# A change to a kernel

A Trainium2 kernel in raw Bass. Each change is traced through the code before it is run; then its result is given, and at the end why.

## The inputs

From the reference program:

~~~python
D_MODEL = 2048
BATCH = 1
SEQ = 256
DEPTH = 2
N_EVEN = (DEPTH + 1) // 2
N_ODD = DEPTH // 2
N_MEM = 256
ROPE_THETA = 500000.0
ROT_FRAC = 4
EPS = 1e-6
Q_BLOCK = 128
MLA_HEADS = 8
MLA_Q_RANK = 512
MLA_KV_RANK = 256
MLA_NOPE = 128
MLA_ROPE = 64
MLA_V = 128
MOBA_HEADS = 8
MOBA_DH = 128
MOBA_BLOCK = 256
MOBA_TOPK = 3
MOBA_QCHUNK = 32
SWA_HEADS = 16
SWA_KV_HEADS = 2
SWA_DH = 64
SWA_WINDOW = 128
DIL_HEADS = 6
DIL_DH = 128
DIL_PATTERNS = ((128, 1), (512, 4), (2048, 16))
MEM_HEADS = 4
MEM_DH = 128
MEMQ_W = MEM_HEADS * MEM_DH
EVEN_VW = MLA_HEADS * MLA_V + MOBA_HEADS * MOBA_DH + MEMQ_W
EVEN_SPLITS = (MLA_Q_RANK, MLA_KV_RANK, MLA_ROPE, 3 * MOBA_HEADS * MOBA_DH, MEMQ_W, EVEN_VW)
EVEN_IN = sum(EVEN_SPLITS)
ODD_VW = SWA_HEADS * SWA_DH + DIL_HEADS * DIL_DH + MEMQ_W
ODD_SPLITS = ((SWA_HEADS + 2 * SWA_KV_HEADS) * SWA_DH, 3 * DIL_HEADS * DIL_DH, MEMQ_W, ODD_VW)
ODD_IN = sum(ODD_SPLITS)
GRID_W = 64
CTX_LEN = 256
N_MIXERS = 2
N_LRU = (DEPTH + 1) // 2
def setup_inputs(seed=0):
    out = dict(first_inputs(seed))
    for name, value in second_inputs(seed + 1).items():
        if name != "x":
            out[name + "_2"] = value
    return out
def setup_inputs(seed=0):
    import zlib
    import numpy as np
    out = dict(_drawn_inputs(seed))
    spreads = {}
    factors = {'ev_norm_g': 8.0,
     'ev_q_norm_g': 8.0,
     'ev_kv_norm_g': 8.0,
     'ev_mem_norm_g': 8.0,
     'od_norm_g': 8.0,
     'od_sinks': 33.362,
     'od_mem_norm_g': 8.0,
     'final_norm_g': 2.807,
     'lru_conv_b_2': 3.117,
     'lru_gate_b_2': 25.695,
     'att_q_norm_2': 8.0,
     'att_k_norm_2': 8.0,
     'att_lambda_2': 6.981,
     'att_subln_2': 4.822}
    for name, (base, spread) in spreads.items():
        noise = np.random.default_rng([zlib.crc32(name.encode()), seed]).standard_normal(out[name].shape)
        drawn = base * np.exp(spread * noise) if base else spread * noise
        out[name] = __import__('jax').numpy.asarray(drawn.astype(out[name].dtype))
    for name, factor in factors.items():
        out[name] = (out[name] * factor).astype(out[name].dtype)
    return out
~~~

## The kernel

This version passes the check below. Parts that the changes do not touch are left out, as marked.

~~~python
import math
from contextlib import ExitStack
import numpy as np
import concourse.bass as bass
from concourse import mybir
F32 = mybir.dt.float32
F32R = mybir.dt.float32r
ACT = mybir.ActivationFunctionType
ALU = mybir.AluOpType
AX = mybir.AxisListType.X
P = 128
SEQ = 256
D = 2048
KT = D // P
TT = SEQ // P
EPS = 1e-6
NEG = -1e30
MLA_HEADS, MLA_QR, MLA_KVR, NOPE, ROPE, MLA_DV = 8, 512, 256, 128, 64, 128
# ... lines 19 to 22 left out
EV_CKV = MLA_QR
EV_KPE = EV_CKV + MLA_KVR
EV_LAT = EV_KPE + ROPE
# ... lines 26 to 40 left out
OD_IN = OD_GATE + OD_VW
EV_QA = EV_QKV
EV_KVA = EV_QA + MLA_HEADS * (NOPE + ROPE)
ATT_HEADS, ATT_DH = 16, 64
GROUPS = 4
LRU_C = 8.0
LAM_INIT = 0.8 - 0.6 * math.exp(-0.3 * 1)
CHUNK = 512
SLOTS = 8
HIS = 4
UNIT = 2 * CHUNK
# ... lines 52 to 104 left out
    for _name, _, _n in _tile:
# ... lines 106 to 114 left out
    def s_at(self, tt, kt=0):
# ... lines 116 to 145 left out
        for _ in range(places.count(k)):
# ... lines 147 to 161 left out
EV_PRE, OD_PRE = (6, 11), (0, 2)
EV_FILL, OD_FILL = (0, 2, 4, 9, 1, 3, 5, 10, 7), (1, 9, 3, 4, 5, 6, 10, 11, 7)
# ... lines 164 to 208 left out
for _stage, _n in (("od_out", 36), ("lru_in", 64), ("lru_out", 40), ("att_in", 128), ("att_out", 32)):
    _queue([(_stage, u) for u in range(_n)])
POS = {unit: at for at, unit in enumerate(RING)}
assert len(POS) == len(RING)
# ... lines 213 to 219 stand in the diff
    SPLIT_BEFORE.append(sum(_made))
    if _name == "mod":
        LO_BY.append(None)
# ... lines 223 to 226 left out
SPLIT_UNITS = [U for U, by in enumerate(LO_BY) if by is not None]
# ... lines 228 to 239 left out
EVICTED = ([(stage, c) for stage in ("mkv0", "mkv1", "ev_a") for c in range(2)] + [("ev_b", c) for c in EV_PRE + EV_FILL]
# ... lines 241 to 252 left out
LAST_OF = {multiplied(*chunk) - 1: chunk for chunk in EVICTED}
# ... lines 254 to 284 left out
YT = [("ev", p, 4 + j % 4) for j, p in enumerate((8, 9))] + [("ev", p, 2 + p % 2) for p in (4, 5, 6, 7)] + [("ev", p, 6 + p % 2) for p in range(4)] \
    + [("od", p, (0, 4, 5, 2, 4, 5, 2, 4, 5)[p]) for p in range(9)]
YT_AT = {(layer, p): j for j, (layer, p, _) in enumerate(YT)}
# ... lines 288 to 294 stand in the diff
    with ctx:
        def sb(name, shape, dtype=F32, owner=ctx):
            return owner.enter_context(nc.sbuf_tensor(name, shape, dtype))
        def sem(name):
            return ctx.enter_context(nc.semaphore(name))
        PS = ctx.enter_context(nc.psum_tensor("ps", [P, 8, CHUNK], F32))
        X = sb("x_res", [P, TT, D])
# ... lines 302 to 305 left out
        MODT = sb("mod_t", [P, 2, 48, 2])
        BC = sb("bcast", [P, 272])
        ST = sb("stats", [P, 9, 4])
        HS = sb("head_stats", [P, 2, 16])
        SC = sb("scalars", [P, 512])
# ... lines 311 to 326 left out
        BUF = sb("second_block", [P, 17536])
        FTH = sb("features_hi", [P, KT, 2 * SEQ], F32R)
        FTL = sb("features_lo", [P, KT, 2 * SEQ], F32R)
# ... lines 330 to 350 left out
        ident = const("ident")
        SUBG, QG, KG, SINK = BC[:, 0:128], BC[:, 128:192], BC[:, 192:256], BC[:, 256:272]
        MKV = MKVB[:].rearrange("p (l t c) -> p l t c", l=2, t=TT)
        HE = HB[:, 0:TT * EV_W].rearrange("p (t c) -> p t c", c=EV_W)
        HO = HB[:, 0:TT * OD_IN].rearrange("p (t c) -> p t c", c=OD_IN)
        MEMX = MEMB[:].rearrange("p (t d) -> p t d", t=TT)
        GR = GRB[:].rearrange("p (v c) -> p v c", c=P)
        HQ = AR[:, 0:TT * EV_LAT].rearrange("p (t c) -> p t c", c=EV_LAT)
# ... lines 359 to 367 left out
        S = a_s.rearrange("p (a c) -> p a c", a=2)
# ... lines 369 to 371 left out
        NM, LS, RL, ES, SN = (HS[:, :, j:j + 2] for j in (0, 2, 4, 6, 8))
        XN, CN, CX = (BUF[:, j * TT * D:(j + 1) * TT * D].rearrange("p (t d) -> p t d", t=TT) for j in range(3))
        FG = BUF[:, 12288:12288 + D]
        TMP_B = BUF[:, 14336:16384].rearrange("p (j c) -> p j c", j=4)
# ... lines 376 to 390 left out
        MSC = SC[:, 440:504]
        G_LAT, G_CTX, G_ATT = BUF[:, 12288:14336], BUF[:, 14336:16384], BUF[:, 0:D]
# ... lines 393 to 398 left out
        RQK = d_qk.rearrange("p (t c) -> p t c", t=6)
        RV = d_v.rearrange("p (t c) -> p t c", t=4)
        RG = d_g.rearrange("p (t c) -> p t c", t=2)
        DYT = d_y.rearrange("p (k s) -> p k s", s=SEQ)
# ... lines 403 to 405 left out
        OS = d_os.rearrange("p (t c) -> p t c", t=TT)
        DSQ = BUF[:, 13312:16384]
        DT1, DT2 = d_qkt[:, 0:512], d_qkt[:, 512:1024]
        DS48, DS8 = SC[:, 0:48], SC[:, 48:56]
        DYH, DYL = FTH[:, :, 0:SEQ], FTL[:, :, 0:SEQ]
        s_const, s_consta, s_rows, s_mem, s_x, s_bc, s_ctx, s_fg, s_cx2, s_out = map(sem, (
            "const_loaded", "first_const_loaded", "vector_rows_loaded", "mem_loaded", "x_loaded", "bcast_loaded",
            "ctx_loaded", "final_g_loaded", "ctx_loaded_again", "out_stored"))
        s_w = [sem(f"weights_landed{j}") for j in range(SLOTS)]
        s_hi, s_lo, s_lop, s_wused = map(sem, ("weights_hi", "weights_lo_by_vector", "weights_lo_by_gpsimd", "weight_units_used"))
        s_vt, s_vec, s_cond, s_cs = map(sem, ("vectors_transposed", "vectors_ready", "cond_hi", "cond_ready"))
        s_sq, s_sqc, s_ms, s_rt, s_rs = map(sem, ("squares_summed", "chunk_squares_summed", "mean_square", "root_taken", "rstd_ready"))
        s_xn, s_xt, s_tmp, s_xh, s_xl = map(sem, ("rows_normalized", "rows_transposed", "features_scaled", "features_hi", "features_lo"))
        s_gd, s_ge, s_rh, s_re = map(sem, ("chunk_first_tile_done", "chunk_evicted", "residual_gated", "residual_added"))
        s_rope, s_kpe, s_kpt = map(sem, ("rope_done", "kpe_transposed", "kpe_ready"))
        s_kd, s_kdt, s_kts, s_t1, s_qk, s_sc, s_sm, s_mx, s_ex, s_pt, s_pe, s_o, s_rl, s_ys, s_yt, s_yh, s_ye = map(sem, (
# ... lines 422 to 424 left out
        s_sk, s_sk2, s_l2 = map(sem, ("sink_shifted", "sink_max", "sink_added"))
        s_mods, s_modt, s_modd, s_msc = map(sem, ("mod_rows_ready", "mod_summed", "mod_ready", "mod_scale_ready"))
        s_dve = sem("vector_step")
        s_lam, s_exl, s_ltab, s_xg, s_xn0, s_xn1 = map(sem, (
            "lru_decay_ready", "lru_exp_ready", "lru_table_ready", "x_times_final_g", "rows0_chunk_normalized", "rows1_chunk_normalized"))
        SQUARED = np.cumsum([2, 2, 4, 2, 2]).tolist()
        s_gw = [sem(f"gate_weights_landed{b}") for b in range(2)]
        s_cv, s_xc, s_gt, s_sg, s_gs, s_ab, s_w2a, s_w2, s_sqr, s_ix, s_b, s_sn, s_hsum, s_y, s_bv = map(sem, (
            "lru_conv_tap", "lru_conv", "lru_gates", "lru_sigmoids", "lru_silu", "lru_a", "lru_a2", "lru_1ma2", "lru_sqrt",
            "lru_ix", "lru_b", "lru_scan", "lru_sum", "lru_y", "lru_block_vectors"))
        s_yhi, s_ylo = map(sem, ("y_hi", "y_lo"))
        s_dg, s_gb, s_gbe = map(sem, ("gate_diag", "gate_bcast", "gate_bcast_ready"))
        s_dqe, s_dstep, s_tstep, s_pstep, s_dm, s_dp0, s_qn = map(sem, (
            "diff_chunk_evicted", "diff_head_step", "diff_tail_step", "diff_prep_step", "diff_qk_ms", "diff_qk_root", "diff_qk_normal"))
        s_e1, s_e2, s_e3, s_e4, s_e5, s_e8, s_e9, s_e10, s_e11, s_oe = map(sem, (
# ... lines 440 to 452 stand in the diff
        def lo_made(U, i=None, per=0, turns=0):
            pool, before = LO_BY[U]
            return s_lop if pool else s_lo, at(before + 1 - turns * per, i, per)
# ... lines 456 to 458 left out
        def _(sp):
            sp.dma_start(CST[:], consts[:, 0:NCONST_ALL]).then_inc(s_const, 16)
            sp.dma_start(MEMX, t["mem"].rearrange("b (t p) d -> p (b t) d", p=P)).then_inc(s_mem, 16)
            for v, tile in enumerate(VECTORS):
                row = 0
                for name, layer, n in tile:
# ... lines 465 to 468 left out
                    sp.dma_start(GR[row:row + n, v, :], src.rearrange("(r c) -> r c", c=P)).then_inc(s_rows, 16)
                    row += n
            def unit(U, w, k0, nk, col, n, i=None, per=0):
                dst = raw(U, nk * n).rearrange("p (k n) -> p k n", k=nk)
                cols = col if i is None else sp.snap(col)
                if U + per >= SLOTS:
                    sp.wait_ge(*raw_free(U + per - SLOTS, i, per, 1 if per else 0))
                src = w.rearrange("(k p) n -> p k n", p=P)[:, k0:k0 + nk, bass.ds(cols, n)]
                sp.dma_start(dst, src).then_inc(s_w[U % SLOTS], 16)
# ... lines 478 to 483 left out
            def weights(U, stage, u):
# ... lines 485 to 492 left out
                else:
                    name, col = {"mkv0": ("ev_w_mem_kv", 0), "mkv1": ("od_w_mem_kv", 0), "ev_b": ("ev_w_in", EV_LAT), "uq": ("ev_w_uq", 0),
                                 "ukv": ("ev_w_ukv", 0), "ev_out": ("ev_w_out", 0), "od_b": ("od_w_in", 0), "od_out": ("od_w_out", 0)}[stage]
                    unit(U, t[name][0], 2 * j, 2, col + c * CHUNK, CHUNK)
            for U, (stage, u) in enumerate(RING[:FIRST_LOOPED]):
                weights(U, stage, u)
                if U == 3:
                    sp.dma_start(X[:], t["x"].rearrange("b (t p) d -> p (b t) d", p=P)).then_inc(s_x, 16)
                    sp.dma_start(CSTA[:], consts[:, NCONST_ALL:NCONST]).then_inc(s_consta, 16)
            gwv = t["lru_gate_w_2"][0].rearrange("d g n c e -> c d g n e")
            lw = t["lru_w_in_2"][0]
            def lru_units(i):
                loop = i is not None
                for b in range(2):
# ... lines 507 to 511 left out
                    if loop:
                        sp.wait_ge(s_gt, i * 2 + b - 1)
                    else:
                        sp.wait_ge(s_xn, 1)
                    for d in range(2):
                        for g in range(2):
                            sp.dma_start(GW[:, b, d * 2 + g, :], gwv[:, d, g, bass.ds(n, 1), :]).then_inc(s_gw[b], 16)
# ... lines 519 to 522 left out
            for u in range(KT // 2):
                unit(UNIT0["lru_out"] + 32 + u, t["lru_w_out_2"][0], u * 2, 2, 3 * CHUNK, CHUNK)
            def att_units(i=None):
                for j in range(4):
                    for u in range(8):
                        unit(UNIT0["att_in"] + j * 8 + u, t["att_w_in_2"][0], u * 2, 2, j * D if i is None else i * CHUNK + j * D,
                             CHUNK, i, 32)
            att_units()
            with sp.Fori(1, GROUPS) as i:
                att_units(i)
            for j, (c, u) in enumerate(OUT_UNITS[:16]):
                unit(UNIT0["att_out"] + j, t["att_w_out_2"][0], u * 2, 2, c * CHUNK, CHUNK)
            with sp.Fori(2, 4) as i:
                for u in range(8):
# ... lines 537 to 545 stand in the diff
                pe.wait_ge(*lo_made(U, i, per))
            def multiply(U, k0, nk, kt, n, tiles, x, i=None, per=0, hold=None, order=None, tile_done=None):
                split_ready(U, i, per)
                k_first, k_last = order or (0, kt - 1)
                wh, wl = (w.rearrange("p (k n) -> p k n", k=nk) for w in (high(U, nk * n), low(U, nk * n)))
                for m, bank in tiles:
                    if hold is not None and m in hold:
                        pe.wait_ge(*hold[m])
                    for k in range(k0, k0 + nk):
                        xh, xl = x(k, m)
                        for j, (a, w) in enumerate(((xh, wh), (xh, wl), (xl, wh))):
                            mm = pe.matmul(PS[:, bank, 0:n], a, w[:, k - k0, :], start=(k == k_first and j == 0), stop=(k == k_last and j == 2))
                    if tile_done is not None and m == tiles[0][0]:
                        mm.then_inc(tile_done, 1)
                mm.then_inc(s_wused, 1)
# ... lines 561 to 564 left out
            def xt(k, m):
                cols = slice(k * SEQ + m * P, k * SEQ + (m + 1) * P)
                return ATH[:, cols], ATL[:, cols]
            def project(stage, u, x=xt):
# ... lines 569 to 572 left out
                multiply(POS[stage, u], 2 * j, 2, kt, unit_width(stage, u) // 2, tiles, lambda k, m: x(k0 + k, m), hold=hold,
                         tile_done=s_gd if POS[stage, u] in LAST_OF else None)
# ... lines 575 to 586 left out
            def to_features(rows, first=0, count=8, before=None):
                for j in range(first, first + count):
                    q = fills[0]
                    if q >= 4:
                        pe.wait_ge(s_tmp, q - 3)
                    if before is not None:
                        before(j)
                    for k in range(2):
                        for tt in range(TT):
                            col = (k * TT + tt) * P
                            mm = pe.transpose(PS[:, 4 + q % 4, col:col + P], rows(tt, 2 * j + k), ident)
                    mm.then_inc(s_xt, 1)
                    fills[0] += 1
            def tiles_of(rows):
                return lambda tt, k: rows[:, tt, k * P:(k + 1) * P]
            def features_ready(ahead=0):
                pe.wait_ge(s_xl, fills[0] - ahead)
# ... lines 604 to 730 left out
            def mem1(k, m):
                cols = slice(k * SEQ + m * P, k * SEQ + (m + 1) * P)
# ... lines 733 to 922 left out
            product("lru_out", 0, KT, CHUNK, all_tiles(0), lru_y)
# ... lines 924 to 927 left out
            product("lru_out", 1, KT, CHUNK, all_tiles(1), ft)
            pe.wait_ge(s_re, RES0["lru_out"] + 1)
            product("lru_out", 2, KT, CHUNK, all_tiles(2), ft)
            pe.wait_ge(s_re, RES0["lru_out"] + 2)
            product("lru_out", 3, KT, CHUNK, [(2, 2), (3, 3)], ft)
            lat = fills[0]
# ... lines 934 to 943 left out
            def att_unit(i, u):
                part, v = divmod(u, 8)
# ... lines 946 to 959 left out
                else:
                    tiles = [(2, 0), (3, 1)]
                    if v == 0:
                        pe.wait_ge(s_dqe, i * 4 + 6)
                if isinstance(i, int):
                    multiply(UNIT0["att_in"] + 32 * (i + 1) + u, 2 * v, 2, KT, CHUNK, tiles, ft, hold=hold)
                else:
                    multiply(UNIT0["att_in"] + 32 + u, 2 * v, 2, KT, CHUNK, tiles, ft, i, 32, hold)
            def qk_transposes(i, j):
                if j == 0:
                    pe.wait_ge(s_qn, i + 2)
                    wait(s_dye, i + 1)
# ... lines 972 to 978 left out
            def scores(i, s, ahead=0):
                j, tt = divmod(s, 2)
                if s == 0:
                    pe.wait_ge(s_dqe, i * 4 + (4 * ahead + 3))
# ... lines 983 to 990 left out
            def weights_transposes(i, s):
                pe.wait_ge(s_e8, i * 8 + (s + 1))
                if s >= 1:
                    pe.wait_ge(s_e10, i * 8 + s)
                for kt in range(4):
                    mm = pe.transpose(PS[:, 6, kt * P:(kt + 1) * P], DE[:, s % 2, 0, kt * P:(kt + 1) * P], ident)
                mm.then_inc(s_e9, 1)
            def weights_values(i, s):
                pe.wait_ge(s_e10, i * 8 + (s + 1))
                if s >= 1:
                    pe.wait_ge(s_oe, i * 8 + s)
                j = s // 2
                for kt in range(4):
                    mm = pe.matmul(PS[:, 7, 0:P], DPT[:, s % 2, kt * P:(kt + 1) * P], RV[:, kt, j * P:(j + 1) * P],
                                   start=(kt == 0), stop=(kt == 3))
                mm.then_inc(s_e11, 1)
            def y_transposes(i, bank):
                pe.wait_ge(s_oy, i + 1)
                for j in range(4):
                    for tt in range(TT):
                        col = (j % 2 * TT + tt) * P
                        mm = pe.transpose(PS[:, bank + j // 2, col:col + P], OS[:, tt, j * P:(j + 1) * P], ident)
                mm.then_inc(s_dyt, 1)
            def projections_behind(i, heads):
                for u in range(16, 24):
                    att_unit(i, u)
                if heads:
                    pe.wait_ge(s_dqe, i * 4 + 6)
                    y_transposes(i, 2)
# ... lines 1020 to 1024 left out
                    att_unit(i, 28 + j)
                    qk_transposes(i, j)
            for u in range(8):
                if u == 0:
# ... lines 1029 to 1041 stand in the diff
                    if s < 7:
                        scores(i, s + 1)
                    att_unit(i, 2 * s)
                    weights_transposes(i, s)
                    att_unit(i, 2 * s + 1)
                    weights_values(i, s)
                projections_behind(i, True)
            with pe.Fori(0, GROUPS - 2) as i:
                heads_behind(i)
            heads_behind(GROUPS - 2)
            def att_y(k, m):
                return DYH[:, k, m * P:(m + 1) * P], DYL[:, k, m * P:(m + 1) * P]
            def out_unit(j):
# ... lines 1055 to 1079 stand in the diff
                    pe.wait_ge(s_re, RES0["att_out"] + c - 1)
                out_unit(j)
        @block.scalar
        def _(act):
            act.dma_start(SUBG, t["att_subln_2"][0].unsqueeze(0).to_broadcast([P, 128])).then_inc(s_bc, 16)
            act.dma_start(QG, t["att_q_norm_2"][0].unsqueeze(0).to_broadcast([P, 64])).then_inc(s_bc, 16)
            act.dma_start(KG, t["att_k_norm_2"][0].unsqueeze(0).to_broadcast([P, 64])).then_inc(s_bc, 16)
            act.dma_start(LV, t["att_lambda_2"][0].rearrange("a b -> (a b)").unsqueeze(0).to_broadcast([P, 256])).then_inc(s_bc, 16)
            act.dma_start(SINK, t["od_sinks"][0].unsqueeze(0).to_broadcast([P, 16])).then_inc(s_bc, 16)
            def hi(U, n=UNIT, i=None, per=0):
# ... lines 1090 to 1092 left out
                act.copy(high(U, n), raw(U, n)).then_inc(s_hi, 1)
            def his(stage, units, n=UNIT, i=None, per=0):
                for u in units:
                    hi(UNIT0[stage] + u, n, i, per)
# ... lines 1097 to 1102 left out
            def squares(r, rows, junk):
                for j, row in enumerate(rows):
                    if SQUARED[r] - len(rows) + j:
                        act.wait_ge(s_sq, SQUARED[r] - len(rows) + j)
                    act.activation(junk[:, 0:row.shape[-1]], row, ACT.Square, accum_out=ST[:, r, j:j + 1]).then_inc(s_sq, 1)
            sums = [0]
            def chunk_squares(tiles, sums_of, c, junk):
                for tt in range(TT):
                    if sums[0]:
                        act.wait_ge(s_sqc, sums[0])
                    act.activation(junk, tiles[:, tt, c * CHUNK:(c + 1) * CHUNK], ACT.Square, accum_out=sums_of[:, tt, c:c + 1]).then_inc(s_sqc, 1)
# ... lines 1114 to 1118 left out
            def scale_features(scale, shift, tmp, first=0, count=8):
                for j in range(first, first + count):
                    q = fills[0]
                    fills[0] += 1
                    act.wait_ge(s_xt, q + 1)
                    if q >= 4:
                        act.wait_ge(s_xl, q - 3)
                    for k in range(2):
                        ins = act.activation(tmp[:, q % 4, k * SEQ:(k + 1) * SEQ], PS[:, 4 + q % 4, k * SEQ:(k + 1) * SEQ], ACT.Identity,
                                             scale=scale(2 * j + k), bias=0.0 if shift is None else shift(2 * j + k))
                    ins.then_inc(s_tmp, 1)
            def evict(stage, c):
                act.wait_ge(s_gd, EVICTED.index((stage, c)) + 1)
                r, j0, n, silu = {"mkv0": 0, "mkv1": 0, "ev_a": 1, "ev_b": 1, "uq": 2, "ukv": 2, "od_b": 3, "od_c": 3}[stage], 0, CHUNK, False
                cols = slice(c * CHUNK, (c + 1) * CHUNK)
                if stage in ("mkv0", "mkv1"):
                    rows = MKV[:, 0 if stage == "mkv0" else 1]
                elif stage == "ev_a":
                    rows, cols, n = HQ, slice(EV_CKV, EV_LAT) if c else slice(0, MLA_QR), EV_LAT - EV_CKV if c else MLA_QR
                elif stage == "ev_b":
                    rows, silu = HE, c >= EV_GATE // CHUNK
                elif stage == "uq":
                    rows, cols = HE, slice(EV_QA + c * CHUNK, EV_QA + (c + 1) * CHUNK)
                elif stage == "ukv":
                    rows, j0, cols = HE, 2, slice(EV_KVA + c * CHUNK, EV_KVA + (c + 1) * CHUNK)
                elif stage == "od_b":
                    rows, silu = HO, c >= OD_GATE // CHUNK
                else:
                    rows, silu, n, cols = HO, True, OD_IN % CHUNK, slice(OD_IN // CHUNK * CHUNK, OD_IN)
# ... lines 1148 to 1298 left out
            mod_scale = lambda j: (lambda k: MSC[:, 16 * j + k:16 * j + k + 1])
            mod_shift = lambda l, w: (lambda k: MODT[:, l, k, w:w + 1])
# ... lines 1301 to 1314 left out
            def rows1_normalized(c):
                cols = slice(c * CHUNK, (c + 1) * CHUNK)
# ... lines 1317 to 1326 left out
            def y_hi(first, count, dest, src):
                for k in range(first, first + count):
                    act.copy(dest[:, k, :], src[:, k, :]).then_inc(s_yhi, 1)
# ... lines 1330 to 1356 left out
            def gate_rows_out(dest, j, bank):
                act.wait_ge(s_gb, j + 1)
                act.copy(dest[:, j % 4 * CHUNK:(j % 4 + 1) * CHUNK], PS[:, bank, :]).then_inc(s_gbe, 1)
# ... lines 1360 to 1394 left out
            def att_hi(i, units):
                for u in units:
                    hi(UNIT0["att_in"] + 32 + u if not isinstance(i, int) else UNIT0["att_in"] + 32 * (i + 1) + u, UNIT,
                       None if isinstance(i, int) else i, 32)
            def take_chunk(i, part, dest, tiles, bank, silu=False):
                act.wait_ge(s_wused, i * 32 + (UNIT0["att_in"] + 32 + 8 * part + 8))
                for m in range(tiles):
                    ins = act.activation(dest[:, m, :], PS[:, bank + m, :], ACT.Silu) if silu else act.copy(dest[:, m, :], PS[:, bank + m, :])
                ins.then_inc(s_dqe, 1)
            def exponentials(i, s, ahead=0):
                act.wait_ge(s_e4, i * 8 + (8 * ahead + s + 1))
                for c in range(2):
                    ins = act.activation(DE[:, s % 2, c, :], PS[:, 4 + c, :], ACT.Exp, bias=NM[:, s % 2, c:c + 1],
                                         accum_out=LS[:, s % 2, c:c + 1])
# ... lines 1409 to 1412 left out
            def outputs_root(i):
                act.wait_ge(s_om, i + 1)
                act.activation(DS8, DS8, ACT.Sqrt).then_inc(s_or, 1)
            def outputs_out(i, bank):
                act.wait_ge(s_dyt, i + 1)
                for j in range(2):
                    y = DYT[:, 4 * i + 2 * j:4 * i + 2 * j + 2, :] if isinstance(i, int) else DYT[:, bass.ds(i * 4 + 2 * j, 2), :]
                    ins = act.copy(y, PS[:, bank + j, :].rearrange("p (k s) -> p k s", k=2))
                ins.then_inc(s_dye, 1)
            def qk_out(i, j):
                act.wait_ge(s_e1, i * 4 + (j + 5))
                act.copy(DQK[:, j, 0:CHUNK], PS[:, 2, :])
                act.copy(DQK[:, j, CHUNK:CHUNK + SEQ], PS[:, 3, 0:SEQ]).then_inc(s_e2, 1)
            def projections_behind(i, heads, tail=False):
# ... lines 1427 to 1436 left out
                take_chunk(i, 2, RV, 4, 4)
                for u in range(28, 32):
                    att_hi(i, [u])
                    if tail:
                        y_hi(2 * (u - 28), 2, DYH, DYT)
                if tail:
                    act.wait_ge(s_dye, GROUPS - 1)
                for j in range(4):
                    att_hi(i, [32 + j])
                    if tail and j < 2:
                        y_hi(8 + 2 * j, 2, DYH, DYT)
                    qk_out(i, j)
# ... lines 1449 to 1460 stand in the diff
                    if s < 7:
                        exponentials(i, s + 1)
                    att_hi(i, [2 * s + 4])
                    weights_out(i, s)
                    att_hi(i, [2 * s + 5])
                    if s == 3:
                        take_chunk(i, 0, RQK[:, 4:6, :], 2, 2)
                projections_behind(i, True, tail)
            with act.Fori(0, GROUPS - 2) as i:
# ... lines 1470 to 1490 stand in the diff
        def _(dve):
            steps = [0]
            def link(ins):
# ... lines 1494 to 1496 left out
            def lo(U, n=UNIT, i=None, per=0):
                dve.wait_ge(s_hi, at(SPLIT_BEFORE[U] + 1, i, per))
                dve.tensor_tensor(out=low(U, n), in0=raw(U, n), in1=high(U, n).bitcast(F32),
                                  op=ALU.subtract).then_inc(s_lo, 1)
            def los(stage, units, n=UNIT, i=None, per=0):
                for u in units:
                    if i is not None or not LO_BY[UNIT0[stage] + u][0]:
                        lo(UNIT0[stage] + u, n, i, per)
# ... lines 1505 to 1517 left out
            def mean_square_of_chunks(r, sums_of, summed):
                dve.wait_ge(s_sqc, summed)
                link(dve.tensor_reduce(ST[:, r, 0:TT], sums_of, AX, ALU.add))
                dve.tensor_scalar(ST[:, r, 0:TT], ST[:, r, 0:TT], 1.0 / D, EPS, ALU.mult, ALU.add).then_inc(s_ms, 1)
            def rstd(r, n):
                dve.wait_ge(s_rt, r + 1)
                dve.reciprocal(ST[:, r, 0:n], ST[:, r, 0:n]).then_inc(s_rs, 1)
            fills = [0]
            def split_features(dest_hi, dest_lo, tmp, first=0, count=8, off=0):
                for j in range(first, first + count):
                    q = fills[0]
                    fills[0] += 1
                    dve.wait_ge(s_tmp, q + 1)
                    src, h = tmp[:, q % 4, :], dest_hi(j + off)
                    if len(h.shape) == 3:
                        src = src.rearrange("p (k s) -> p k s", k=2)
                    dve.tensor_copy(h, src).then_inc(s_xh, 1)
                    dve.wait_ge(s_xh, q + 1)
                    dve.tensor_tensor(out=dest_lo(j + off), in0=src, in1=h.bitcast(F32), op=ALU.subtract).then_inc(s_xl, 1)
            def rope(name, x, table, rot, lead):
# ... lines 1538 to 1542 left out
                def part(v, first, end):
                    return v[:, :, :, first:end] if len(lead) == 2 else v[:, :, first:end]
# ... lines 1545 to 1607 left out
            def y_lo_of(layer, p):
                j = YT_AT[layer, p]
                cols = slice(2 * p * SEQ, (2 * p + 2) * SEQ)
# ... lines 1611 to 1754 left out
            done = 0
            for c, u in ((0, 3), (1, 13), (2, 29)):
# ... lines 1757 to 1759 left out
                done = n
# ... lines 1761 to 1805 left out
            part = lambda T, c: (lambda j: T[:, 2 * j:2 * j + 2, c * SEQ:(c + 1) * SEQ])
# ... lines 1807 to 1811 left out
            last = slice(3 * CHUNK, 4 * CHUNK)
# ... lines 1813 to 1831 left out
            def rows0_normalized(c):
                cols = slice(c * CHUNK, (c + 1) * CHUNK)
# ... lines 1834 to 1861 left out
            def recur(n):
# ... lines 1863 to 1874 left out
                dve.tensor_tensor(out=HSC[:, 0, :], in0=HSC[:, 0, :], in1=HSC[:, 1, :], op=ALU.add).then_inc(s_hsum, 1)
# ... lines 1876 to 1878 left out
            def y_lo(first, count, dest_hi, dest_lo, src, base):
                for k in range(first, first + count):
                    dve.wait_ge(s_yhi, base + k + 1)
                    dve.tensor_tensor(out=dest_lo[:, k, :], in0=src[:, k, :], in1=dest_hi[:, k, :].bitcast(F32),
                                      op=ALU.subtract).then_inc(s_ylo, 1)
# ... lines 1884 to 1888 left out
            for tt in range(TT):
                ins = dve.scalar_tensor_tensor(out=X[:, tt, :], in0=X[:, tt, :], scalar=ST[:, 5, tt:tt + 1], in1=FG, op0=ALU.mult, op1=ALU.mult)
# ... lines 1891 to 1893 left out
                    decays(block_n(b, i), b)
                    conv(block_n(b + 1, i), 1 - b)
                    recur(block_n(b, i))
# ... lines 1897 to 1903 stand in the diff
            y_lo(4, KT - 5, FTH, FTL, YL, 0)
            los("lru_out", range(4, 6))
            y_lo(KT - 1, 1, FTH, FTL, YL, 0)
            def gate_diagonals(j, layer, w):
                if j >= 2:
                    dve.wait_ge(s_gb, j - 1)
                for k in range(4):
                    ins = dve.tensor_scalar(DIAG(j)[:, k, :], ident, MODT[:, layer, 2 * KT + 4 * (j % 4) + k, w:w + 1], None, ALU.mult)
                ins.then_inc(s_dg, 1)
            def gated_residual(stage, c, used, tiles, gates, bank, rows, scratch, again=0):
                cols = slice(c * CHUNK, (c + 1) * CHUNK)
                q = RES0[stage] + c + again
                dve.wait_ge(s_wused, used)
                dve.wait_ge(s_gbe, rows)
                dve.wait_ge(s_re, q)
                for m in range(len(tiles)):
                    ins = dve.tensor_tensor(out=scratch[:, m * CHUNK:(m + 1) * CHUNK], in0=PS[:, bank + m, :], in1=gates[m][:, cols], op=ALU.mult)
                ins.then_inc(s_rh, 1)
                dve.wait_ge(s_rh, q + 1 - RES0["lru_out"])
                for m in range(len(tiles)):
                    x = tiles[m][:, cols]
                    ins = dve.tensor_tensor(out=x, in0=scratch[:, m * CHUNK:(m + 1) * CHUNK], in1=x, op=ALU.add)
                ins.then_inc(s_re, 1)
            def lru_residual(c, first=0, count=4, again=0):
                tiles = [CX[:, 0, :], CX[:, 1, :], X[:, 0, :], X[:, 1, :]][first:first + count]
                gated_residual("lru_out", c, multiplied("lru_out", c + again), tiles, [G_CTX, G_CTX, G_LAT, G_LAT][first:first + count],
                               4 * ((c + 1) % 2) + first, 8, BUF[:, 4096:6144], again)
# ... lines 1931 to 1962 left out
            PER_HEADS, PER_TAIL, PER_PREP = 8 * 3, 5, 12
            def linker(s, i, per):
                done = [0]
                def link(ins):
                    done[0] += 1
                    ins.then_inc(s, 1)
                    dve.wait_ge(s, i * per + done[0])
                return link, done
            def att_lo(i, units):
                for u in units:
                    U = UNIT0["att_in"] + 32 + u if not isinstance(i, int) else UNIT0["att_in"] + 32 * (i + 1) + u
                    if not LO_BY[U][0]:
                        lo(U, UNIT, None if isinstance(i, int) else i, 32)
# ... lines 1976 to 1986 left out
            def output(i, s):
                dve.wait_ge(s_e11, i * 8 + (s + 1))
                dve.tensor_copy(OS[:, s % 2, s // 2 * P:(s // 2 + 1) * P], PS[:, 7, 0:P]).then_inc(s_oe, 1)
            oflat = OS[:].rearrange("p t c -> p (t c)")
            oh = oflat.rearrange("p (g c) -> p g c", c=P)
            def outputs_square(i, link):
                dve.wait_ge(s_oe, i * 8 + 8)
                link(dve.tensor_tensor(out=DSQ[:, 0:1024], in0=oflat, in1=oflat, op=ALU.mult))
                link(dve.tensor_reduce(DS8, DSQ[:, 0:1024].rearrange("p (g c) -> p g c", c=P), AX, ALU.add))
                dve.tensor_scalar(DS8, DS8, 1.0 / P, EPS, ALU.mult, ALU.add).then_inc(s_om, 1)
            def outputs_gate(i, link):
                dve.wait_ge(s_or, i + 1)
                link(dve.reciprocal(DS8, DS8))
                link(dve.tensor_tensor(out=oh, in0=oh, in1=DS8.unsqueeze(2).to_broadcast([P, 8, P]), op=ALU.mult))
                link(dve.tensor_tensor(out=oh, in0=oh, in1=SUBG.unsqueeze(1).to_broadcast([P, 8, P]), op=ALU.mult))
                dve.tensor_tensor(out=oflat, in0=oflat, in1=RG[:].rearrange("p t c -> p (t c)"), op=ALU.mult).then_inc(s_oy, 1)
# ... lines 2003 to 2030 left out
            def projections_behind(i, heads, tail=False):
                att_lo(i, [20])
                if heads:
                    link, done = linker(s_tstep, i, PER_TAIL)
# ... lines 2035 to 2040 left out
                link, done = linker(s_pstep, i + 1, PER_PREP)
# ... lines 2042 to 2049 left out
                att_lo(i, [26])
                qk_rotate(4, link)
                att_lo(i, [27])
                qk_rotate(5, link)
                assert done[0] == PER_PREP
                for u in range(28, 32):
                    att_lo(i, [u])
                    if tail:
                        y_lo(2 * (u - 28), 2, DYH, DYL, DYT, KT)
                for j in range(4):
                    if j == 2:
                        maxima(i, 0, 1)
# ... lines 2062 to 2072 stand in the diff
                for s in range(8):
                    combine(i, s, link)
                    if s < 7:
                        maxima(i, s + 1)
                    att_lo(i, [2 * s + 4, 2 * s + 5])
                    output(i, s)
                assert done[0] == PER_HEADS
                projections_behind(i, True, tail)
            with dve.Fori(0, GROUPS - 2) as i:
                heads_behind(i)
# ... lines 2083 to 2107 stand in the diff
            att_residual(1)
# ... lines 2109 to 2115 stand in the diff
                pool.wait_ge(s_hi, at(SPLIT_BEFORE[U] + 1, i, 8))
                pool.tensor_tensor(out=low(U), in0=raw(U), in1=high(U).bitcast(F32),
                                   op=ALU.subtract).then_inc(s_lop, 1)
            pool.wait_ge(s_rope, roped("swa0"))
# ... lines 2120 to 2132 left out
            for c in range(3):
                cols = slice(c * CHUNK, (c + 1) * CHUNK)
                pool.wait_ge(s_re, RES0["od_out"] + c + 1)
# ... lines 2136 to 2141 left out
            for b in range(2):
                for u in range(4):
                    weights_lo(UNIT0["lru_in"] + 4 * b + u)
            with pool.Fori(0, KT // 2 - 1) as i:
                for b in range(2):
                    lru_ix(b, i)
                    for u in range(4):
                        weights_lo(UNIT0["lru_in"] + 4 * b + 8 + u, i)
# ... lines 2150 to 2155 stand in the diff
                    weights_lo(UNIT0[stage] + u)
_INS = ("x", "mem", "ev_norm_g", "ev_w_in", "ev_q_norm_g", "ev_w_uq", "ev_kv_norm_g", "ev_w_ukv", "ev_mem_norm_g",
        "ev_w_mem_kv", "ev_w_out", "od_norm_g", "od_w_in", "od_sinks", "od_mem_norm_g", "od_w_mem_kv", "od_w_out",
        "final_norm_g", "c_2", "ctx_2", "c_ctx_2", "mod_w_2", "mod_b_2", "norm_g_2", "lru_w_in_2", "lru_conv_w_2",
# ... lines 2160 to 2175 left out
~~~

## The check

Each version is built for the chip and then run in the instruction-level simulator with its race detector on. The run must end, and the outputs must be finite and agree with the reference within bounds. A version can fail by a data race, a semaphore race, a deadlock, NaN or inf, wrong values, a read of memory that it has not written, or a refusal by the build. The simulator fills memory that was never written with NaN and refuses most reads of bytes that still belong to an earlier tile. The race detector takes semaphore waits and drains, with what follows from them, as order. Queue order serves between TensorE's matmuls and transposes, except in the row-tile case below; on another engine it does not order a compute instruction's write after an earlier compute instruction's read, whatever the distance. It also counts as data races, when nothing orders them, two engines on one PSUM bank and 32-partition quadrant, reads included; two matmuls from different row tiles of one tiling mode into one bank and quadrant; and two Pool instructions in which different Q7 cores both read or both write the same 16 partitions, the cores being counted from each operand's start partition. A wait on an engine's compute instruction covers its earlier compute instructions. Most reads of SBUF or PSUM bytes last written under another tensor's name are refused, padding included.

## Change 1, to the kernel above

~~~diff
--- before.py
+++ after.py
@@ -213,7 +213,7 @@
 UNIT0 = {stage: POS[stage, 0] for stage in ("od_out", "lru_in", "lru_out", "att_in", "att_out")}
 LO_BY = []
 def shared_lo(name, u):
-    return u % 2 == 1 and (name == "lru_out" and u >= 32 or name == "att_in" and u < 16)
+    return name == "lru_out" and u < 4 or u % 2 == 1 and (name == "lru_out" and u >= 32 or name == "att_in" and u < 16)
 SPLIT_BEFORE = []
 _made = [0, 0]
 for _name, _u in RING:
@@ -288,7 +288,8 @@
 RES0 = {"ev_out": 0, "od_out": 4, "lru_out": 8, "att_out": 13}
 MODS_BEFORE_MLA = sum(POS["mod", 8 * m + 7] < POS["ukv", 0] for m in range(N_MOD))
 FEATURES_LAT, FEATURES_OD, FEATURES_CTX = 24, 27, 35
-LAT_BEHIND = {2: (0, 1), 3: (2,), 4: (3, 4), 5: (5,), 6: (6,), 7: (7,)}
+LAT_BEHIND = {2: (), 3: (0, 1), 4: (2, 3), 5: (4,), 6: (5, 6), 7: (7,)}
+ROWS_IN_KEYS = {5: (0, 1), 6: (2, 3), 7: (4, 5), 8: (6,), 9: (7,)}
 CTX_BEHIND = {28: (4,), 30: (5,), 32: (6,), 34: (7, 2), 35: (0, 1, 3)}
 def build(nc, t, consts, out):
     ctx = ExitStack()
@@ -440,13 +441,14 @@
             "diff_qk_transposed", "diff_qk_ready", "diff_scores", "diff_max", "diff_exp", "diff_weights",
             "diff_w_transposed", "diff_w_ready", "diff_o", "diff_o_ready"))
         s_om, s_or, s_oy, s_dyt, s_dye = map(sem, ("diff_o_ms", "diff_o_root", "diff_y", "diff_y_transposed", "diff_y_ready"))
+        s_osq = sem("diff_o_square")
         N_CONST_BC = 5
         S_ROWS = 16 * sum(len(tile) for tile in VECTORS)
         OUT_AHEAD = 6
         OUT_UNITS = ([(c, u) for c in range(2) for u in range(OUT_AHEAD)] + [(c, u) for c in range(2) for u in range(OUT_AHEAD, 8)]
                      + [(c, u) for c in range(2, 4) for u in range(8)])
         OUT_DONE = [max(j for j, unit in enumerate(OUT_UNITS) if unit[0] == c) + 1 for c in range(4)]
-        OUT_FILL = ((0, 1), (2,), (3, 4), (5,), (6, 7), (8,), (9, 10), (11,))
+        OUT_FILL = ((0,), (1, 2), (3,), (4, 5), (6,), (7, 8), (9,), (10, 11))
         block = ctx.enter_context(nc.Block())
         def landed(U, i=None, per=0):
             return at(16 * (U // SLOTS + 1), i, 16 * per // SLOTS)
@@ -537,9 +539,15 @@
                     unit(UNIT0["att_out"] + u, t["att_w_out_2"][0], u * 2, 2, i * CHUNK, CHUNK, i, 8)
             ov = out.rearrange("b (t p) d -> p (b t) d", p=P)
             for c in range(4):
-                sp.wait_ge(s_re, RES0["att_out"] + c + 1)
-                sp.dma_start(ov[:, :, c * CHUNK:(c + 1) * CHUNK], X[:, :, c * CHUNK:(c + 1) * CHUNK]).then_inc(s_out, 16)
-            sp.wait_ge(s_out, 64)
+                cols = slice(c * CHUNK, (c + 1) * CHUNK)
+                if c < 3:
+                    sp.wait_ge(s_re, RES0["att_out"] + c + 1)
+                    sp.dma_start(ov[:, :, cols], X[:, :, cols]).then_inc(s_out, 16)
+                else:
+                    for tt in range(TT):
+                        sp.wait_ge(s_re, RES0["att_out"] + 4 + tt)
+                        sp.dma_start(ov[:, tt, cols], X[:, tt, cols]).then_inc(s_out, 16)
+            sp.wait_ge(s_out, 80)
         @block.tensor
         def _(pe):
             def split_ready(U, i=None, per=0):
@@ -1029,13 +1037,14 @@
                     pe.wait_ge(s_re, RES0["att_out"] - 1)
                 pe.wait_ge(s_xl, lat + u + 1)
                 att_unit(-1, u)
-                if u == 4:
+                for j in ROWS_IN_KEYS.get(u, ()):
                     pe.wait_ge(s_xn, 5)
-                if u >= 4:
-                    to_features(tiles_of(CN), 2 * (u - 4), 2)
-            features_ready()
+                    to_features(tiles_of(CN), j, 1)
             for u in range(8, 16):
+                pe.wait_ge(s_xl, lat + 8 + (u - 8) + 1)
                 att_unit(-1, u)
+                for j in ROWS_IN_KEYS.get(u, ()):
+                    to_features(tiles_of(CN), j, 1)
             projections_behind(-1, False)
             def heads_behind(i):
                 for s in range(8):
@@ -1055,25 +1064,32 @@
                 c, u = OUT_UNITS[j]
                 if c == 0:
                     pe.wait_ge(s_ylo, KT + 2 * u + 2)
-                multiply(UNIT0["att_out"] + j, 2 * u, 2, KT, CHUNK, [(m, 2 * ((c + 1) % 2) + m) for m in range(TT)], att_y)
+                multiply(UNIT0["att_out"] + j, 2 * u, 2, KT, CHUNK, [(m, 2 * ((c + 1) % 2) + m) for m in range(TT)], att_y,
+                         tile_done=s_gd if j == len(OUT_UNITS) - 1 else None)
             last = GROUPS - 1
             pe.wait_ge(s_e2, 4 * GROUPS)
             for s in range(8):
                 if s < 7:
                     scores(last, s + 1)
-                for j in OUT_FILL[s]:
+                if s:
+                    weights_values(last, s - 1)
+                for n, j in enumerate(OUT_FILL[s]):
                     if j == OUT_AHEAD:
                         pe.wait_ge(s_dqe, 4 * GROUPS)
-                    if j == OUT_FILL[s][-1] and len(OUT_FILL[s]) > 1:
+                    out_unit(j)
+                    if n == 0:
                         weights_transposes(last, s)
-                    out_unit(j)
-                if len(OUT_FILL[s]) == 1:
-                    weights_transposes(last, s)
-                weights_values(last, s)
+            weights_values(last, 7)
             for j in range(8, 12):
                 gate_row(j, 4 + j % 2, j - 1 if j >= 10 else 0)
             pe.wait_ge(s_oe, 8 * GROUPS)
-            y_transposes(last, 6)
+            for q in range(2):
+                pe.wait_ge(s_oy, GROUPS + q)
+                for j in range(2 * q, 2 * q + 2):
+                    for tt in range(TT):
+                        col = (j % 2 * TT + tt) * P
+                        mm = pe.transpose(PS[:, 6 + q, col:col + P], OS[:, tt, j * P:(j + 1) * P], ident)
+                mm.then_inc(s_dyt, 1)
             for j in range(2 * OUT_AHEAD, len(OUT_UNITS)):
                 c, u = OUT_UNITS[j]
                 if c >= 2 and u == 0:
@@ -1449,12 +1465,14 @@
                     if j == 2:
                         exponentials(i, 0, 1)
                 take_chunk(i, 3, RG, 2, 0, silu=True)
-            att_hi(-1, range(5, 8))
-            for j in range(4):
-                att_hi(-1, [8 + j])
-                scale_features(mod_scale(3), mod_shift(1, 1), TMP_B, 2 * j, 2)
-            take_chunk(-1, 0, RQK[:, 4:6, :], 2, 2)
-            att_hi(-1, range(12, 20))
+            att_hi(-1, range(5, 10))
+            for u, behind in ROWS_IN_KEYS.items():
+                if u == 7:
+                    take_chunk(-1, 0, RQK[:, 4:6, :], 2, 2)
+                for j in behind:
+                    scale_features(mod_scale(3), mod_shift(1, 1), TMP_B, j, 1)
+                att_hi(-1, [5 + u])
+            att_hi(-1, range(15, 20))
             projections_behind(-1, False)
             def heads_behind(i, tail=False):
                 for s in range(8):
@@ -1470,21 +1488,27 @@
                 heads_behind(i)
             heads_behind(GROUPS - 2, True)
             last = GROUPS - 1
+            def output_squares(s):
+                act.wait_ge(s_oe, last * 8 + s + 1)
+                g = s % 2 * 4 + s // 2
+                act.activation(BUF[:, 1920:2048], OS[:, s % 2, s // 2 * P:(s // 2 + 1) * P], ACT.Square, accum_out=DS8[:, g:g + 1]).then_inc(s_osq, 1)
             for s in range(8):
                 if s < 7:
                     exponentials(last, s + 1)
-                if len(OUT_FILL[s]) > 1:
-                    his("att_out", [OUT_FILL[s][0] + 4])
+                if s:
+                    output_squares(s - 1)
+                his("att_out", [OUT_FILL[s][0] + 4])
                 weights_out(last, s)
-                his("att_out", [OUT_FILL[s][-1] + 4])
-            for j in range(8, 10):
+                his("att_out", [j + 4 for j in OUT_FILL[s][1:]])
+            output_squares(7)
+            act.wait_ge(s_osq, 8)
+            outputs_root(last)
+            for j in range(8, 12):
                 gate_rows_out(G_ATT, j, 4 + j % 2)
-            outputs_root(last)
-            for j in range(10, 12):
-                gate_rows_out(G_ATT, j, 4 + j % 2)
-            outputs_out(last, 6)
-            act.wait_ge(s_dye, GROUPS)
-            y_hi(2 * OUT_AHEAD, KT - 2 * OUT_AHEAD, DYH, DYT)
+            for q in range(2):
+                k = 2 * OUT_AHEAD + 2 * q
+                act.wait_ge(s_dyt, GROUPS + q)
+                act.copy(DYH[:, k:k + 2, :], PS[:, 6 + q, :].rearrange("p (k s) -> p k s", k=2)).then_inc(s_yhi, 2)
             with act.Fori(2, 4) as i:
                 his("att_out", range(8), i=i, per=8)
         @block.vector
@@ -1897,7 +1921,6 @@
             decays(block_n(KT - 2), 0)
             conv(block_n(KT - 1), 1)
             recur(block_n(KT - 2))
-            los("lru_out", range(0, 4))
             y_lo(0, 4, FTH, FTL, YL, 0)
             decays(block_n(KT - 1), 1)
             recur(block_n(KT - 1))
@@ -2062,11 +2085,12 @@
                     att_lo(i, [32 + j])
                     if tail and j < 2:
                         y_lo(8 + 2 * j, 2, DYH, DYL, DYT, KT)
-            att_lo(-1, range(5, 8))
-            for j in range(4):
-                att_lo(-1, [8 + j])
-                split_features(part(FTH, 0), part(FTL, 0), TMP_B, 2 * j, 2)
-            att_lo(-1, range(12, 20))
+            att_lo(-1, range(5, 10))
+            for u, behind in ROWS_IN_KEYS.items():
+                for j in behind:
+                    split_features(part(FTH, 0), part(FTL, 0), TMP_B, j, 1)
+                att_lo(-1, [5 + u])
+            att_lo(-1, range(15, 20))
             projections_behind(-1, False)
             def heads_behind(i, tail=False):
                 link, done = linker(s_dstep, i, PER_HEADS)
@@ -2083,25 +2107,49 @@
             heads_behind(GROUPS - 2, True)
             last = GROUPS - 1
             link, done = linker(s_dstep, last, PER_HEADS)
+            tail_link, _ = linker(s_tstep, last, PER_TAIL)
             for s in range(8):
                 combine(last, s, link)
                 if s < 7:
                     maxima(last, s + 1)
+                if s:
+                    output(last, s - 1)
                 los("att_out", [j + 4 for j in OUT_FILL[s]])
-                output(last, s)
-                if s == 2:
+                if s == 1:
+                    dve.wait_ge(s_dqe, 4 * GROUPS)
+                    tail_link(dve.tensor_tensor(out=RG[:].rearrange("p t (j c) -> p (t j) c", c=P), in0=RG[:].rearrange("p t (j c) -> p (t j) c", c=P),
+                                                in1=SUBG.unsqueeze(1).to_broadcast([P, 8, P]), op=ALU.mult))
                     dve.wait_ge(s_e2, 4 * GROUPS)
-                if s in (2, 3):
-                    gate_diagonals(8 + s - 2, 1, 0)
-            link, done = linker(s_tstep, last, PER_TAIL)
-            outputs_square(last, link)
+                if s in (3, 4):
+                    gate_diagonals(8 + s - 3, 1, 0)
+            output(last, 7)
+            dve.wait_ge(s_osq, 8)
+            dve.tensor_scalar(DS8, DS8, 1.0 / P, EPS, ALU.mult, ALU.add).then_inc(s_om, 1)
+            dve.wait_ge(s_or, GROUPS)
+            tail_link(dve.reciprocal(DS8, DS8))
+            dve.wait_ge(s_oe, 8 * GROUPS)
+            for q in range(2):
+                for j in range(2 * q, 2 * q + 2):
+                    for tt in range(TT):
+                        o, g = OS[:, tt, j * P:(j + 1) * P], tt * 4 + j
+                        ins = dve.scalar_tensor_tensor(out=o, in0=o, scalar=DS8[:, g:g + 1], in1=RG[:, tt, j * P:(j + 1) * P],
+                                                       op0=ALU.mult, op1=ALU.mult)
+                ins.then_inc(s_oy, 1)
             for j in range(10, 12):
                 gate_diagonals(j, 1, 0)
-            outputs_gate(last, link)
-            y_lo(2 * OUT_AHEAD, KT - 2 * OUT_AHEAD, DYH, DYL, DYT, KT)
+            for q in range(2):
+                k = 2 * OUT_AHEAD + 2 * q
+                dve.wait_ge(s_yhi, KT + k + 2)
+                dve.tensor_tensor(out=DYL[:, k:k + 2, :], in0=PS[:, 6 + q, :].rearrange("p (k s) -> p k s", k=2),
+                                  in1=DYH[:, k:k + 2, :].bitcast(F32), op=ALU.subtract).then_inc(s_ylo, 2)
             def att_residual(c):
                 gated_residual("att_out", c, UNIT0["att_out"] + OUT_DONE[c], [X[:, 0, :], X[:, 1, :]], [G_ATT, G_ATT], 2 * ((c + 1) % 2), 12,
                                BUF[:, 13312:14336])
+            def last_residual(tt):
+                if tt == 0:
+                    dve.wait_ge(s_gd, len(EVICTED) + 1)
+                gated_residual("att_out", 3, UNIT0["att_out"] + OUT_DONE[3] - (1 - tt), [X[:, tt, :]], [G_ATT], tt, 12,
+                               BUF[:, 13312 + tt * CHUNK:13824 + tt * CHUNK], tt)
             los("att_out", range(16, 18))
             att_residual(0)
             los("att_out", range(18, 20))
@@ -2109,7 +2157,8 @@
             los("att_out", range(20, 28))
             att_residual(2)
             los("att_out", range(28, 32))
-            att_residual(3)
+            last_residual(0)
+            last_residual(1)
         @block.gpsimd
         def _(pool):
             def weights_lo(U, i=None):
@@ -2150,6 +2199,8 @@
                     pool.wait_ge(s_y, i * 2 + (b + 3))
                     block_vectors(b, i * 2 + (b + 2))
             lru_ix(KT - 2)
+            for u in range(4):
+                weights_lo(UNIT0["lru_out"] + u)
             lru_ix(KT - 1)
             for stage, units in (("lru_out", range(33, 40, 2)), ("att_in", range(1, 16, 2))):
                 for u in units:
~~~

### Trace

1. Hunks in order.
- `shared_lo`: lru_out units 0-3 have their low half made by Pool.
- `LAT_BEHIND` is shifted; `ROWS_IN_KEYS` is new.
- `s_osq` is new; `OUT_FILL` is regrouped.
- SP: chunk 3 is stored per row tile, with `s_out` 80.
- PE: context transposes move behind att_in units 5-9, with waits per unit; the last group's loop is reordered; `s_gd` goes on the last unit; y transposes are done in two halves (banks 6, 7).
- ACT: hi copies and scalings are reordered, `take_chunk(-1, 0)` comes earlier, `output_squares` writes BUF 1920:2048 and DS8, and DYH is copied from PSUM.
- DVE: four `los` are removed, the last group is reordered, RG is premultiplied by SUBG, DYL comes from PSUM, and the last residual is split.
- Pool: four `weights_lo` are added.

2. Low halves of lru_out 0-3. Does the count fit? `LO_BY` is built in ring order: lru_in, then lru_out 0-3, then 33, 35, and so on. Pool issues them between `lru_ix(KT - 2)` and `lru_ix(KT - 1)`, after all lru_in ones and before 33. The order matches, and DVE drops exactly those four. Could Pool stall before `lru_ix(KT - 1)`? It waits for `s_hi` of unit 3. The old DVE waited for that same hi before `decays(block_n(KT - 1), 1)`, so those hi copies do not depend on DVE's last block. ACT's lines there are left out, but no printed line makes a cycle.

3. `LAT_BEHIND`: its use is left out. It still holds features 0 to 7 in order, so no printed line breaks.

4. Context features. PE: after unit 5, fills 0,1; after 6, fills 2,3; after 7, fills 4,5; after 8, fill 6; after 9, fill 7. Unit 8+v waits for `s_xl` lat+9+v, which is context fill v. Unit 8 needs fill 0, unit 14 fill 6, unit 15 fill 7; each is issued earlier. Do banks 4-7 collide with key units 8 and 9? The key bank lines are left out. The same `att_unit` runs 8-15 in `heads_behind` beside scores (4, 5), transposes (6) and values (7), so keys use banks 0-3. Value units from 16 on take banks 4-7, after unit 15 waited for lat+16, which follows every ACT read of the fills.

5. Deadlock there? Unit U+4's hi needs unit U multiplied (HIS = 4). ACT: hi 5-9 (9 needs unit 5), scale 0,1, hi 10 (unit 6), scale 2,3, hi 11 (unit 7), take (unit 7), scale 4,5, hi 12. Hi 12 needs unit 8, which needs fill 0 split and possibly the take; both come earlier. Hi 13 needs unit 9, after scale 6; hi 14 needs unit 10 with fill 2 split. DVE splits in the same order, and its lo 10 and lo 12 follow their hi. Nothing is circular.

6. `take_chunk(-1, 0, RQK[:, 4:6, :])` now runs before fills 4-7 are transposed out of CN (BUF 4096:8192). Does RQK overlap CN? The layout of `d_qk` is left out. Sizes 3072+2048+1024+4096+1024 = 11264, and 2048+11264 = 13312, where DSQ starts. That suggests a region packed after G_ATT. If `d_qk` starts at 2048, RQK 4:6 is 4096:5120, which is CN row tile 0, features k 0-7. Those are fills 0-3, for which ACT has already waited on `s_xt`. Fills 4-7 read k 8-15. Under that layout the place is just safe.

7. Last group, PE at trip s: scores(s+1), values(s-1), first out unit, transposes(s), then the rest. Trip 0: scores 1, unit 0, transposes 0. Trip 3: scores 4, values 2, unit 4, transposes 3, unit 5. Trip 7: values 6, unit 10, transposes 7, unit 11, then values 7. Unit 4 needs lo 4, made at DVE trip 0 after hi 4, which needs unit 0. Unit 11 needs lo 11 from trip 5 (j = 7). Unit 6, the first in banks 0 and 1, still waits for `s_dqe` 16. DPT slot s%2 is rewritten after `s_e9` of s, which PE reaches after values(s-1). Bank 7: values(s) waits for `s_oe` of s-1, incremented by `output`. No cycle: DVE output(s-1) needs values(s-1), which needs ACT weights_out(s-1) from the previous trip.

8. `output_squares` reuses junk 1920:2048 without waiting on `s_osq`. Are two ACT writes unordered? Square(s) waits for `s_oe` s+1, from DVE output(s), from `s_e11`, from values(s), which waits for `s_e10` of weights_out(s). That ACT instruction follows square(s-1), and a wait covers earlier ones. Ordered. Gate row 11 writes 1536:2048 after `act.wait_ge(s_osq, 8)`. DS8's previous readers are linked DVE steps before `s_oe` 25. Group index `s % 2 * 4 + s // 2` equals `tt * 4 + j`. If `d_qk` starts at 2048 as supposed in step 6, G_ATT at 0:2048 lies below the packed region.

9. DVE tail. `tail_link` starts at 15: the RG step reaches 16, the reciprocal 17. RG is final at `s_dqe` 16. `s_om` reaches 4, and ACT waits for 4. DS8 is read after the linked reciprocal, OS after `s_oe` 32. `s_oy` goes 4, 5; PE waits GROUPS+q = 4, 5. Multiplying RG by SUBG first leaves the same product. Gate diagonals 8, 9 need `s_gb` 7, 8; 10 needs 9, and PE issues row 8 before waiting for diagonal 10. ACT runs the root before the rows, and DVE gives `s_om` without needing rows.

10. y halves. Banks 6 and 7 are free: weights_out(7) is before values(7), and PE waits for `s_oe` 32. `s_dyt` goes 4, 5. `s_yhi` stands at 16+12 = 28, then 30, 32; DVE waits 16+14 = 30 and 32. `s_ylo` likewise reaches 30, 32, and `out_unit` waits 30 for u = 6 and 32 for u = 7. DVE reads bank 6 only after ACT has; ACT may then be in bank 7, another bank. Each DVE op has one PSUM input. `then_inc(s_yhi, 2)` on a compute instruction: the Trainium skill's overview page says compute semaphores increment by 1. Whether the builder refuses a 2 is not shown; this remains a risk.

11. Last residual. Chunk 3 uses banks 0, 1, and tile 0's last matmul increments `s_gd` to len(EVICTED)+1. The loop is tile-major, so bank 0 is complete while PE writes bank 1. Tile 0 waits for 31 units used, tile 1 for 32. q is 16 and 17; the `s_rh` waits are 9 and 10; `s_re` reaches 17 and 18, as SP waits. Scratches 13312:13824 and 13824:14336 are disjoint, and `s_re` 16 covers residual 2. Five stores give 80.

12. Weighing: no failure follows from the printed lines. The riskiest new access is the early write of RQK 4:6 over CN, closed by ACT's `s_xt` wait for fill 3 under the inferred layout. After it come the junk square, closed by the `s_oe` chain, and the increment by 2. The forecast is a pass.

Verdict before the run: it passes the check (chance of passing: 80 in 100).

### Result

The version passed the check.

## Why change 1 passed

A near version failed with a data race:

~~~text
PsumBankConflict: PSUM bank conflict (core 0): Activation READ(ps) and the earlier DVE READ(ps) both use PSUM bank 7, partitions 0-31, and nothing orders them: the earlier instruction is DVE instruction #1795 and engine Activation is only synchronized with DVE instructions through #1794.
Prior Instruction I-18786 : DVE TensorCopy wait:S[diff_o]>=25 out=[dt.float32@second_block_set+16384:[[17536, 128], [1, 128]]] in=[dt.float32@ps_set+3584:[[4096, 128], [1, 128]]]  update:S[diff_o_ready]++1
[cut]
~~~

From that version to this one:

~~~diff
--- before.py
+++ after.py
@@ -1004,11 +1004,8 @@
                     mm = pe.transpose(PS[:, 6, kt * P:(kt + 1) * P], DE[:, s % 2, 0, kt * P:(kt + 1) * P], ident)
                 mm.then_inc(s_e9, 1)
-            last = GROUPS - 1
             def weights_values(i, s):
                 pe.wait_ge(s_e10, i * 8 + (s + 1))
                 if s >= 1:
                     pe.wait_ge(s_oe, i * 8 + s)
-                    if i is last:
-                        pe.wait_ge(s_osq, s)
                 j = s // 2
                 for kt in range(4):
@@ -1070,4 +1067,5 @@
                 multiply(UNIT0["att_out"] + j, 2 * u, 2, KT, CHUNK, [(m, 2 * ((c + 1) % 2) + m) for m in range(TT)], att_y,
                          tile_done=s_gd if j == len(OUT_UNITS) - 1 else None)
+            last = GROUPS - 1
             pe.wait_ge(s_e2, 4 * GROUPS)
             for s in range(8):
@@ -1492,7 +1490,7 @@
             last = GROUPS - 1
             def output_squares(s):
-                act.wait_ge(s_e11, last * 8 + s + 1)
+                act.wait_ge(s_oe, last * 8 + s + 1)
                 g = s % 2 * 4 + s // 2
-                act.activation(BUF[:, 1920:2048], PS[:, 7, 0:P], ACT.Square, accum_out=DS8[:, g:g + 1]).then_inc(s_osq, 1)
+                act.activation(BUF[:, 1920:2048], OS[:, s % 2, s // 2 * P:(s // 2 + 1) * P], ACT.Square, accum_out=DS8[:, g:g + 1]).then_inc(s_osq, 1)
             for s in range(8):
                 if s < 7:
~~~

The place most easily broken is the new square of each head's output on ACT. DVE's `output` copies bank 7 into OS (`dve.tensor_copy(OS[:, s % 2, ...], PS[:, 7, 0:P]).then_inc(s_oe, 1)`), and ACT now needs the same values.

In the passing version `output_squares` starts with `act.wait_ge(s_oe, last * 8 + s + 1)` and reads the OS slice in SBUF. The wait is met only once DVE's copy is complete, and the square does not touch bank 7 at all.

The near version waited on `s_e11`, which only says that PE has finished the values, and read `PS[:, 7, 0:P]`. DVE's copy waits on the same count, so both readers were released together. The message shows exactly this pair: DVE TensorCopy with `wait:S[diff_o]>=25`, which is `last * 8 + 1` for s = 0, against an Activation read of bank 7 that is synchronized only through DVE #1794, while the copy is #1795.

The deciding rule is that two engines may not be in one PSUM bank and quadrant unordered, reads included. It stands in the check, in the message and in the Trainium skill's PSUM page, where two simultaneous reads raise `PSUM_COLLISION` on trn2.

The near version's `pe.wait_ge(s_osq, s)` guarded only the next overwrite by PE, not reader against reader.

The trace in hindsight. The forecast was right. Step 8 decided it: it quoted the chain from `s_oe` through `output` to `output_squares`, though it used it for the junk buffer and named no bank 7 hazard between ACT and DVE. Step 9 took OS and DS8 as ordered, which holds. Step 10 applied the bank rule to banks 6 and 7 correctly: the DVE subtract waits for `s_yhi` 30, then 32, after ACT's copy of the same bank.

Step 6 rested on a guessed start of 2048 for `d_qk`, and steps 2, 3 and 4 on left-out lines. The run reports nothing in the simulator on the early write of RQK 4:6, and it shows that the build accepts `then_inc(s_yhi, 2)`; behaviour on a chip is not run.

To carry over. When a second engine starts to use a matmul result that another engine already evacuates, check whether it reads the PSUM bank beside that reader on the same producer semaphore, or reads the SBUF copy after the evacuation's own increment.
